# A change to a kernel

A Trainium2 kernel in Tile. Each change is traced through the code before it is run; then its result is given, and at the end why.

## The inputs

From the reference program:

~~~python
D_MODEL = 2048
BATCH = 1
SEQ = 256
DEPTH = 2
GRID_W = 64
CTX_LEN = 256
EPS = 1e-6
NA_HEADS = 16
NA_HEAD_DIM = 128
NA_WIDTH = NA_HEADS * NA_HEAD_DIM
NA_KH = 8
NA_KW = 16
SSD_HEAD_DIM = 64
SSD_WIDTH = D_MODEL
SSD_HEADS = SSD_WIDTH // SSD_HEAD_DIM
SSD_GROUPS = 8
SSD_HPG = SSD_HEADS // SSD_GROUPS
SSD_STATE = 128
SSD_CONV = 5
SSD_CHUNK = 128
SSD_XBC = SSD_WIDTH + 2 * SSD_GROUPS * SSD_STATE
SC_WIDTH = D_MODEL
SC_CONV = 3
MIX_WIDTH = NA_WIDTH + SSD_WIDTH
COL_Q = 0
COL_GATE_A = COL_Q + NA_WIDTH
COL_Z = COL_GATE_A + NA_WIDTH
COL_K = COL_Z + SSD_WIDTH
COL_V = COL_K + NA_WIDTH
COL_XBC = COL_V + NA_WIDTH
COL_DT = COL_XBC + SSD_XBC
EVEN_IN = COL_DT + 2 * SSD_HEADS
ODD_IN = 4 * SC_WIDTH
N_EVEN = (DEPTH + 1) // 2
N_ODD = DEPTH // 2
kernel_name = 'hybrid_natten_ssd_shortconv_dit'
_drawn_inputs = setup_inputs
def setup_inputs(seed: int = 0) -> dict:
    key = jax.random.key(seed)
    ks = jax.random.split(key, 21)
    nrm = jax.random.normal
    dt0 = jnp.exp(jax.random.uniform(ks[11], (N_EVEN, 2, SSD_HEADS), minval=float(np.log(1e-3)), maxval=float(np.log(1e-1))))
    return {
        'x': nrm(ks[0], (BATCH, SEQ, D_MODEL), jnp.float32),
        'c': nrm(ks[1], (BATCH, D_MODEL), jnp.float32),
        'ctx': nrm(ks[2], (BATCH, CTX_LEN, D_MODEL), jnp.float32),
        'c_ctx': nrm(ks[3], (D_MODEL,), jnp.float32),
        'ada_w': nrm(ks[4], (DEPTH, D_MODEL, 3 * D_MODEL), jnp.float32) * (0.5 * D_MODEL ** -0.5),
        'ada_b': nrm(ks[5], (DEPTH, 3 * D_MODEL), jnp.float32) * 0.02,
        'norm_g': 1.0 + 0.05 * nrm(ks[6], (DEPTH, D_MODEL), jnp.float32),
        'na_ssd_w_in': nrm(ks[7], (N_EVEN, D_MODEL, EVEN_IN), jnp.float32) * D_MODEL ** -0.5,
        'ssd_conv_w': nrm(ks[8], (N_EVEN, SSD_CONV, SSD_XBC), jnp.float32) * SSD_CONV ** -0.5,
        'ssd_conv_b': nrm(ks[9], (N_EVEN, SSD_XBC), jnp.float32) * 0.02,
        'ssd_a_log': jnp.log(jax.random.uniform(ks[10], (N_EVEN, 2, SSD_HEADS), minval=1.0, maxval=16.0)),
        'ssd_dt_bias': dt0 + jnp.log(-jnp.expm1(-dt0)),
        'ssd_d': 1.0 + 0.1 * nrm(ks[12], (N_EVEN, SSD_HEADS), jnp.float32),
        'ssd_norm_g': 1.0 + 0.05 * nrm(ks[13], (N_EVEN, SSD_WIDTH), jnp.float32),
        'q_norm_g': 1.0 + 0.05 * nrm(ks[14], (N_EVEN, NA_HEAD_DIM), jnp.float32),
        'k_norm_g': 1.0 + 0.05 * nrm(ks[15], (N_EVEN, NA_HEAD_DIM), jnp.float32),
        'na_rpb': nrm(ks[16], (N_EVEN, NA_HEADS, 2 * NA_KH - 1, 2 * NA_KW - 1), jnp.float32) * 0.1,
        'na_ssd_w_out': nrm(ks[17], (N_EVEN, MIX_WIDTH, D_MODEL), jnp.float32) * MIX_WIDTH ** -0.5,
        'sc_w_in': nrm(ks[18], (N_ODD, D_MODEL, ODD_IN), jnp.float32) * D_MODEL ** -0.5,
        'sc_conv_w': nrm(ks[19], (N_ODD, SC_CONV, SC_WIDTH), jnp.float32) * SC_CONV ** -0.5,
        'sc_w_out': nrm(ks[20], (N_ODD, SC_WIDTH, D_MODEL), jnp.float32) * SC_WIDTH ** -0.5,
    }
def setup_inputs(seed=0):
    import zlib
    import numpy as np
    out = dict(_drawn_inputs(seed))
    spreads = {}
    factors = {'ctx': 3.036,
     'ssd_conv_b': 8.0,
     'ssd_d': 7.602,
     'ssd_norm_g': 4.706,
     'q_norm_g': 8.0,
     'k_norm_g': 8.0,
     'na_rpb': 64.0}
    for name, (base, spread) in spreads.items():
        noise = np.random.default_rng([zlib.crc32(name.encode()), seed]).standard_normal(out[name].shape)
        drawn = base * np.exp(spread * noise) if base else spread * noise
        out[name] = jnp.asarray(drawn.astype(out[name].dtype))
    for name, factor in factors.items():
        out[name] = (out[name] * factor).astype(out[name].dtype)
    return out
~~~

## The kernel

This version passes the check below. Parts that the changes do not touch are left out, as marked.

~~~python
from collections import defaultdict, deque
from contextlib import ExitStack
import concourse.bass as bass
import concourse.tile as tile
from concourse import mybir
from concourse._compat import with_exitstack
F32 = mybir.dt.float32
F32R = mybir.dt.float32r
AF = mybir.ActivationFunctionType
ALU = mybir.AluOpType
AX = mybir.AxisListType
D = 2048
KB = 16
EPS = 1e-6
COL_Q, COL_G, COL_Z, COL_K, COL_V, COL_X = 0, 2048, 4096, 6144, 8192, 10240
COL_B, COL_C, COL_DT = 12288, 13312, 14336
# ... lines 17 to 60 left out
                return n / 1.2 + 3, 190
            if ins[0].dtype == F32R:
                return 9 + 0.434 * n, 190
            return 2 * max(55, n / 1.2) * (0.27 if cols == 32 else 0.52 if cols == 64 else 1) + (80 if cols < 128 else 0), 190
        if e == "DVE":
            if op == "Memset":
                return n * 0.26 + 60, 90
            if op in ("Reciprocal", "TensorReduce"):
                return n * 1.04 + 70, 90
            if len([a for a in ins if self.size(a) >= n]) >= 2 or op == "ISA" or self.psum(ins):
                return n * 1.22 + 70, 90
            return n * 0.6 + 130, 90
        if e == "ACT":
            return n * 0.85 + 150 + (200 if len(outs) > 1 else 0), 100
        if e == "POOL":
            return (n * 186 if n < 70 else n * 2.4) + 150, 60
        return 60, 0
    @staticmethod
    def psum(aps):
        return any(a.tensor.name.startswith("bank") for a in aps)
    def add(self, b):
        i = b.ins
        e, op = self.NAMES[str(i.engine).split(".")[-1]], i.opcode
        ins = [x.bass_ap for x in i.ins if hasattr(x, "bass_ap")]
        outs = [x.bass_ap for x in i.outs if hasattr(x, "bass_ap")]
        ki, ko = [k for a in ins for k in self.keys(a)], [k for a in outs for k in self.keys(a)]
        s = self.t[e]
        for k in ki:
            s = max(s, self.w[k] + 60)
        for k in ko:
            s = max(s, 0.0 if e == "PE" else self.w[k] + 60, self.r[k] + 60)
        if op == "DMACopy":
            n = 4
            for _, c in outs[0].ap:
                n *= c
            self.t[e] = s + 450
            if e == "SP":
                self.dma = max(self.dma, s + 1000) + n / self.RATE
                done = free = self.dma + 1000
            else:
                done = free = max(self.dma, s + 1000) + n / self.RATE + 2500
        else:
            d, lat = self.cost(e, op, i, ins, outs)
            if e == "DVE" and not self.psum(ins + outs) and self.pool[0] <= s < self.pool[1]:
                s = self.pool[1]
            if e == "POOL":
                self.pool = (s, s + d)
            self.t[e] = s + d
            free, done = s + d, s + d + lat
        for k in ki:
            self.r[k] = max(self.r[k], free)
            self.last[k[0]] = max(self.last[k[0]], free)
        for k in ko:
            self.w[k] = done
            self.last[k[0]] = max(self.last[k[0]], done)
        return b
class Task:
    def __init__(self, gen, tmps=0, halves=0, late=0):
        self.gen, self.tmps, self.halves, self.late, self.cond, self.on = gen, tmps, halves, late, None, False
@with_exitstack
def kernel_body(ctx: ExitStack, tc, x, cx, ada0, w0, adaT, w_in, w_out, sc_in, sc_out, rpb, small, const,
                       strict, rows, scr, out):
    nc = tc.nc
    PS = bass.MemoryType.PSUM
    sb = ctx.enter_context(tc.tile_pool(name="sb", bufs=1))
    pj = ctx.enter_context(tc.tile_pool(name="pj", bufs=1, space=PS))
    dr = ctx.enter_context(tc.tile_pool(name="dr", bufs=1, space=bass.MemoryType.DRAM))
    ctx.enter_context(tc.manual_schedule())
    V, S, G, T, DMA = nc.vector, nc.scalar, nc.gpsimd, nc.tensor, nc.sync
    DMA2 = nc.scalar
    plan = Plan()
    E = plan.add
    def st(shape, tag, dt=F32, name=None):
        return sb.tile(list(shape), dt, tag=tag, name=name or tag, bufs=1)
    def drt(shape, name):
        return dr.tile(list(shape), F32, name="dram_" + name)
    GEM = (range(0, 16), range(16, 48), range(48, 64))
    NTMP, NHALF, NRAW, NW = 9, 8, 5, 3
    free_t = [st([128, 512], f"tmp{k}") for k in range(NTMP)]
    free_h = [st([128, 256], f"half{k}") for k in range(NHALF)]
    free_b = [pj.tile([128, 512], F32, tag=f"bank{k}", name=f"bank{k}", bufs=1) for k in range(8)]
    free_r = [st([128, 1024], f"raw{k}") for k in range(NRAW)]
# ... lines 143 to 149 stand in the diff
    xrow.append(st([128, D], "KL", name="x1"))
    more.append(st([128, 1024], "QL", name="rawL"))
    sz, xtm, yi = st([128, 4, 256], "sz"), st([128, 2, 512], "xtm"), st([128, 4, 256], "yi")
    PTs = st([128, 2, 4, 256], "PT")
    PT = [PTs[:, k] for k in range(2)]
    spare = [t.rearrange("p a b -> p (a b)") for t in (PT[0], PT[1])]
    free_r += spare
    once = [t.rearrange("p a b -> p (a b)") for t in (xtm, yi)]
    free_r += once
    spare_names = {t.tensor.name for t in spare + more}
    once_names = {t.tensor.name for t in once}
    def take(pool):
        b = min(pool, key=lambda a: plan.last[a.tensor.name])
        pool[:] = [a for a in pool if a is not b]
        return b
    tmp, half, raw_ = (lambda: take(free_t)), (lambda: take(free_h)), (lambda: take(free_r))
    two = lambda ap: ap.rearrange("p (a b) -> p a b", a=2)
    four = lambda ap: ap.rearrange("p (a b) -> p a b", a=4)
    bits = {}
    def mm(o, l, r, start, stop):
        if start:
            bits[o.tensor.name] = o.shape[0] == 128 and o.shape[-1] == 512
        E(T.matmul(o, l, r, start=start, stop=stop, skip_group_check=True))
    def turn(o, i):
        k = i.shape[0]
        bits[o.tensor.name] = False
        E(T.transpose(o, i, ident if k == 128 else ident[:k, :k]))
    urgent, side, back = [], [], []
    got = set()
    HOR = ((urgent, 4500.0), (side, 2500.0), (back, 1500.0))
    budget = [NTMP, NHALF]
    reserve = [0]
    def spawn(q, gen, tmps=0, halves=0, late=0):
        q.append(Task(gen, tmps, halves, late))
    def cap(task, tmps, halves):
        budget[0] += task.tmps - tmps
        budget[1] += task.halves - halves
        task.tmps, task.halves = tmps, halves
    def begin(task):
        if task.on:
            return True
        if task.tmps > budget[0] or task.halves > budget[1]:
            return False
        budget[0] -= task.tmps
        budget[1] -= task.halves
        task.on = True
        run(None, task)
        return True
    def run(q, task):
        while True:
            try:
                task.cond = next(task.gen)
            except StopIteration:
                cap(task, 0, 0)
                task.cond = "end"
                return
            if task.cond[0] != "cap":
                return
            cap(task, *task.cond[1:])
    def grow(task):
        _, t, h = task.cond
        if t - task.tmps > budget[0] or h - task.halves > budget[1]:
            return False
        cap(task, t, h)
        return True
    def may(task, hor, isurg):
        eng, aps, nb = task.cond
        if eng == "if":
            return aps()
        if eng == "grow":
            return grow(task)
        if nb and len(free_b) < nb + (0 if isurg else reserve[0]):
            return False
        if eng == "DVE":
            lows_try()
        now, t = plan.t["PE"], plan.t["ACT" if eng == "AQ" else eng]
        rdy = plan.ready(aps)
        if eng == "AQ":
            return t <= now + hor and rdy <= t
        if hor < 2000 and nb and sorted(plan.last[b.tensor.name] for b in free_b)[nb - 1] + 3000 > now:
# ... lines 230 to 242 left out
    def pump():
        splits_try()
        again = True
        while again:
            again = False
            for q, hor in HOR[:2] if hold[0] else HOR:
                for task in list(q):
# ... lines 250 to 254 left out
                    if may(task, hor, q is urgent):
# ... lines 256 to 262 left out
    def force(ok, qs=(urgent, side)):
        pump()
        while not ok():
            best = None
            for q in qs:
                for task in list(q):
# ... lines 269 to 282 left out
                    if best is None or when_ < best[0]:
                        best = (when_, q, task)
            if best is None:
                raise RuntimeError("nothing to emit: " + str([(k, t.on, t.cond if t.cond is None else t.cond[0],
# ... lines 287 to 291 left out
            sweep(best[1])
            pump()
    def banks(n):
        force(lambda: len(free_b) >= n)
        return [take(free_b) for _ in range(n)]
    def bank(*full_):
        if not full_:
            return take(free_b)
        b = min(free_b, key=lambda a: (bits.get(a.tensor.name) is not full_[0], plan.last[a.tensor.name]))
        free_b[:] = [a for a in free_b if a is not b]
        return b
    def give(pool, *bs):
        pool.extend(bs)
    W_ = lambda eng, *aps, nb=0: (eng, aps, nb)
    when = lambda f: ("if", f, 0)
    sm = st([128, NSMALL], "small")
    E(DMA2.dma_start(sm[:, :NFIRST], small[:, :NFIRST]))
    cs_ = st([128, NCONST], "const")
    E(DMA2.dma_start(cs_[:, :CFIRST], const[:, :CFIRST]))
    P_ = lambda n: sm[:, _off[n][0]:_off[n][1]]
    C_ = lambda n: cs_[:, _coff[n][0]:_coff[n][1]]
    ident, strip, mask, mid, mhalf = C_("ident"), C_("strip"), C_("mask"), C_("mid"), C_("mhalf")
    U, ONES, L = strip[:, 0:128], strip[:, 128:256], strip[:, 256:384]
    loads, wq = deque(), deque()
    pos = dict(load=0, split=0, use=0)
    RAW, HL = {}, {}
    onload = {}
    later = deque()
    DOTS, WHOLE = (3, 4, 5, 6, 7), ()
    static = [True]
    gate = [False]
    started = [False]
    ngem = [0]
    def issue():
        while (loads or later) and (free_r or (loads and callable(loads[0]))):
            if loads and loads[0] is None:
                if not gate[0]:
                    return
                loads.popleft()
                continue
            if loads and callable(loads[0]):
                loads.popleft()()
                continue
            if later and (not loads or (ngem[0] < loads[0][7] and len(RAW) - ngem[0] >= 5 - loads[0][7])):
                kind, key, w, r0, nb, c0, n = later.popleft()
                ngem[0] += 1
            elif loads:
                kind, key, w, r0, nb, c0, n, _ = loads.popleft()
            else:
                return
            raw = raw_()
            v = raw[:, :nb * n].rearrange("p (b c) -> p b c", b=nb)
            if w is ada0 or w is w0 or w is adaT:
                E(DMA.dma_start(raw, w[r0]))
            else:
                E(DMA.dma_start(v, w[r0:r0 + nb * 128, c0:c0 + n].rearrange("(b p) c -> p b c", p=128)))
            RAW[key] = (raw, v)
    nw = [0]
    room = [2]
    def weight(w, r0, nb, c0, n):
        loads.append(("w", nw[0], w, r0, nb, c0, n, room[0]))
        nw[0] += 1
    lows = deque()
    free_w, in_use = deque(range(NW)), deque()
    def place():
        in_use.append(free_w.popleft())
        return in_use[-1]
    def split():
        k = pos["split"]
        raw, v = RAW.pop(k)
        nb, n = v.shape[1], v.shape[2]
        w = place()
        if n == 64:
            while lows:
                low_part()
            W = WH[w].rearrange("p (b c) -> p b c", b=nb)
            E(S.copy(W[:, :, :64], v))
            E(V.tensor_tensor(out=W[:, :, 64:], in0=v, in1=W[:, :, :64].bitcast(F32), op=ALU.subtract))
            HL[k] = (W, None)
            pos["split"] += 1
# ... lines 372 to 378 stand in the diff
        pos["split"] += 1
    def low_part():
        k, H, Lo, v, raw = lows.popleft()
        E(V.tensor_tensor(out=Lo, in0=v, in1=H.bitcast(F32), op=ALU.subtract))
        HL[k] = (H, Lo)
        give_raw(raw)
        issue()
    def lows_try():
        while lows and not hold[0] and plan.ready([lows[0][1]]) <= max(plan.t["PE"], plan.t["DVE"]) + 200:
            low_part()
    def cast_half(b):
        if not b:
            place()
            pos["split"] += 1
        raw, v = RAW[0]
        E((S.copy, V.tensor_copy)[b](WH[0].rearrange("p (b c) -> p b c", b=2)[:, b], v[:, b]))
    def low_half0(b):
        raw, v = RAW[0]
        H, Lo = (w[0].rearrange("p (b c) -> p b c", b=2) for w in (WH, WL))
        E(V.tensor_tensor(out=Lo[:, b], in0=v[:, b], in1=H[:, b].bitcast(F32), op=ALU.subtract))
        if b:
            RAW.pop(0)
            give_raw(raw)
            issue()
    def splits_try():
        if hold[0] or static[0]:
            return
        lows_try()
        while free_w and pos["split"] in RAW:
            if plan.ready([RAW[pos["split"]][1]]) > max(plan.t["PE"], plan.t["ACT"]) + 300:
                return
            split()
            lows_try()
    def use(ahead=0):
        k = pos["use"] + ahead
        while pos["split"] <= k:
            while pos["split"] not in RAW:
                issue()
                if pos["split"] not in RAW:
                    force(lambda: pos["split"] in RAW, (urgent, side, back))
            split()
        while k not in HL:
            low_part()
        splits_try()
        return HL.pop(k)
    def used():
        pos["use"] += 1
        w = in_use.popleft()
        if w is not None:
            free_w.append(w)
        splits_try()
    def q_ada(j, *parts):
        for part in range(2):
            if parts and part not in parts:
                continue
            for q in range(4):
                if part and j in DOTS:
                    loads.append(("a", ("dot", j, q), ada0, 8 * j + 4 + q, 1, 0, 1024, 2))
                elif j in DOTS and q > 1:
                    loads.append(("a", ("dot", j, 2 + q), ada0, 8 * j + q, 1, 0, 1024, 2))
                else:
                    loads.append(("a", ("ada", j, part, q), ada0, 8 * j + 4 * part + q, 4, 0, 256, 2))
    def q_proj(w, c0, nc_, rows=D):
# ... lines 442 to 449 stand in the diff
            free_r.append(raw)
    def later_loads():
        started[0] = True
        free_r[:] = [a for a in free_r if a.tensor.name not in spare_names]
        for q, blocks in enumerate(GEM):
            for h in range(2):
                for m in blocks:
                    later.append(("g", ("gem", m, h), adaT, 2 * m + h, 1, 0, 1024))
    CX = lambda a: COL_X + a * 512
    CK, CV, CQ, CG = (lambda a: COL_K + a * 512), (lambda a: COL_V + a * 512), (lambda a: a * 512), (lambda a: COL_G + a * 512)
    cpad = st([128, KB, 32], "Btm", name="cpad")
    zero = tmp()
    E(V.memset(zero, 0.0))
    E(V.memset(cpad, 0.0))
    cth = st([128, 32], "cth")
    E(S.activation(cth, sm[:, 0:32], AF.Tanh, scale=0.5))
    E(V.scalar_tensor_tensor(out=cth, in0=cth, scalar=1.0, in1=sm[:, 0:32], op0=ALU.add, op1=ALU.mult))
    csil = st([128, 32], "csil")
    E(V.tensor_scalar(out=csil, in0=cth, scalar1=0.5, scalar2=None, op0=ALU.mult))
    E(V.tensor_copy(cpad[:, :, 0], csil[:, 0:16]))
    E(V.tensor_copy(cpad[:, :, 1], csil[:, 16:32]))
    def w_seg(j, *cs):
        for c in cs:
            weight(w0, 4 * j + (CK, CV, CQ, CX).index(c), 2, 0, 512)
    q_ada(0)
    w_seg(0, CK, CV)
    loads.append(None)
    loads.append(lambda: x_load(2))
    w_seg(0, CQ)
    loads.append(lambda: x_load(3))
    w_seg(0, CX)
    weight(w_in, 0, 2, COL_B, 256)
    q_ada(1)
    NAMES = {j: "KVQXB" if j == 7 else "XVQBK" if j % 2 == 0 else "KVQBX" for j in range(1, 8)}
    def q_w(j, i):
        key = NAMES[j][i]
        if key == "B":
            weight(w_in, j * 256, 2, COL_B, 256)
        else:
            w_seg(j, dict(K=CK, V=CV, Q=CQ, X=CX)[key])
    def q_dot(j, *qs):
        for q in qs:
            if j in DOTS:
                loads.append(("a", ("dot", j, q), ada0, 8 * j + 4 + q, 1, 0, 1024, 2))
    def q_rowsA(j):
        for q in (2, 3, 0, 1)[:4 if j in WHOLE else 2]:
            loads.append(("a", ("dot", j, 2 + q if q > 1 else 6 + q), ada0, 8 * j + q, 1, 0, 1024, 2))
    def q_ada2(j):
        for q in range(0 if j in WHOLE else 2):
            loads.append(("a", ("ada", j, 0, q), ada0, 8 * j + q, 4, 0, 256, 2))
    q_w(1, 0)
    q_w(1, 1)
    for j in range(1, 7):
        q_w(j, 2)
        if j + 1 in DOTS:
            q_ada2(j + 1)
            q_dot(j + 1, 2)
            q_dot(j + 1, 3)
        else:
            q_ada(j + 1)
        q_w(j, 3)
        if j + 1 in DOTS:
            q_rowsA(j + 1)
        q_w(j, 4)
        if j == 3:
            loads.append(lambda: E(DMA.dma_start(sm[:, NFIRST:], small[:, NFIRST:])))
            loads.append(lambda: E(DMA.dma_start(cs_[:, CFIRST:], const[:, CFIRST:])))
        q_w(j + 1, 0)
        q_dot(j + 2, 0)
        q_w(j + 1, 1)
        q_dot(j + 2, 1)
    for i in (2, 3, 4):
        q_w(7, i)
    loads.append(later_loads)
    order = list(range(0, 6)) + list(range(8, 16)) + [6, 7]
    ssd_cols = lambda s: [(w_in, COL_B + s * 256, 256), (w_in, COL_C + s * 256, 256), (w_in, COL_X + s * 512, 512),
                          (w_in, COL_Z + s * 512, 512)]
    q_proj(w_in, CG(0), 512)
    for r0 in (0, 1024):
        weight(w_in, r0, 8, COL_DT, 64)
    for j_ in ssd_cols(0)[1::2]:
        q_proj(*j_)
    for a in range(1, 4):
        qk = [(w_in, CQ(a), 512), (w_in, CK(a), 512)]
        gv = [(w_in, CG(a), 512), (w_in, CV(a), 512)][::-1 if a in () else 1]
        for j_ in qk + gv + ssd_cols(a) if a < 3 else qk + ssd_cols(a) + gv:
            q_proj(*j_)
    for ns in ((0, 512), (1024,), (1536,)):
        for ip in order:
            for c0 in ns:
                room[0] = 1
                weight(w_out, ip * 256, 2, c0, 512)
# ... lines 542 to 614 left out
    def chunk(kb0, kind, ps, first, last, lhs=None):
        H, Lo = use()
        nb = H.shape[1]
        for j in range(nb):
            kb = kb0 + j
            aH, aL = (hH[kb], hL[kb]) if lhs is None else lhs(kb)
# ... lines 621 to 748 left out
        H, Lo = use()
# ... lines 750 to 754 left out
        H, Lo = use()
# ... lines 756 to 814 left out
    def cast(i):
        if pos["split"] <= i:
            assert pos["split"] == i and free_w and i in RAW, (i, pos, list(free_w), sorted(k for k in RAW if type(k) is int))
# ... lines 818 to 830 left out
    def block(j):
# ... lines 832 to 844 left out
        after = defaultdict(list)
# ... lines 846 to 872 left out
        for s_, (key, t) in enumerate(run_):
# ... lines 874 to 882 left out
            if key in "KVX":
                if not first:
                    ps = carry.pop(0)
                elif waiting.get((j, s_)) is not None:
# ... lines 887 to 910 left out
            out_s = s_ < 13 and ps is not None
# ... lines 912 to 932 left out
    def first():
# ... lines 934 to 947 left out
        def high(kb, c):
            if hH[kb] is None:
# ... lines 950 to 957 left out
        def lows_(kb, c):
            if hL[kb] is None:
# ... lines 960 to 1038 left out
        def k_lat(k, term):
            for t in range(2):
                if k == 0 and term == 0:
                    box["K", t] = bank()
                H, Lo = (w[0].rearrange("p (b c) -> p b c", b=2) for w in (WH, WL))
# ... lines 1044 to 1048 left out
        def high_terms(key, t):
# ... lines 1050 to 1052 left out
            H = WH[k_].rearrange("p (b c) -> p b c", b=2)
# ... lines 1054 to 1057 left out
        def low_terms(key, t):
            k_ = "KVQ".index(key)
            Lo = WL[k_].rearrange("p (b c) -> p b c", b=2)
# ... lines 1061 to 1104 left out
        def ctx_high(t, k):
            tt = slice(t * 128, (t + 1) * 128)
            for key in "KV":
                if k == 0:
                    box[key, t] = bank()
                for w in (WH, WL):
                    mm(box[key, t], hH[k][:, tt], w["KV".index(key)].rearrange("p (b c) -> p b c", b=2)[:, k],
                       k == 0 and w is WH, False)
        def ctx_low(t, k):
            tt = slice(t * 128, (t + 1) * 128)
            for key in "KV":
                mm(box[key, t], hL[k][:, tt], WH["KV".index(key)].rearrange("p (b c) -> p b c", b=2)[:, k], False, k == 1)
# ... lines 1117 to 1119 left out
        def free_kv():
            for k in range(3):
# ... lines 1122 to 1124 left out
                if w is not None:
# ... lines 1126 to 1266 left out
    written = set()
# ... lines 1268 to 1365 left out
    def head_gen(a, h):
# ... lines 1367 to 1420 left out
        def of(pt, sl, n):
            if sl is None:
# ... lines 1423 to 1716 left out
    def group_gen(s, gi):
# ... lines 1718 to 1772 left out
        py = bank()
        for b in range(2):
            for c in range(2):
                for hh in range(2):
                    c0 = (2 * gi + b) * 128 + hh * 64
                    mm(py[64 * hh:64 * hh + 64, b * 256 + c * 128:b * 256 + (c + 1) * 128], xtm[:, c, c0:c0 + 64],
# ... lines 1779 to 1855 left out
    for k in range(2):
        W, _ = use()
# ... lines 1858 to 1892 left out
    def mix_gen(ip):
        pair = (2 * ip, 2 * ip + 1)
        yield when(lambda: all(i in written or mH[i] is not None for i in pair) and free_rows[0] > (2 * ip + 1) % 16)
        pair = [i for i in pair if mH[i] is None]
# ... lines 1897 to 1920 left out
    passed = set()
    at = [0]
    def res_gen(k, c0, ps):
        cols = slice(c0, c0 + 512)
# ... lines 1925 to 2097 left out
    for ns in ((0, 512), (1024,), (1536,)):
        pss = [banks(2) for n in ns]
        for ip in range(16):
# ... lines 2101 to 2106 left out
            force(lambda: mH[2 * order[ip] + 1] is not None)
            hold[0] = len(passed) == 3 and ip >= NTAIL
            if hold[0]:
                if ip > NTAIL:
                    continue
                force(lambda: all(mH[2 * order[q] + 1] is not None for q in range(NTAIL, 16)))
# ... lines 2113 to 2137 left out
        if len(ns) == 2:
            force(lambda: attn[0] == 32 and not side)
            x1 += [st([128, D], "KT", name="x1a"), st([128, D], "Vt", name="x1b")]
            for H, Lo in ((KL[:, 0:2], KL[:, 2:4]), (QT, QL), (st([128, 4, 256], "gt", F32R, name="wH5"), st([128, 4, 256], "sz", F32R, name="wL5"))):
                free_w.append(len(WH))
                WH.append(H.rearrange("p a b -> p (a b)"))
                WL.append(Lo.rearrange("p a b -> p (a b)"))
# ... lines 2145 to 2239 left out
    for i in range(4):
        for part, gen in ((1, cg_gen), (2, hv_gen), (3, gg_gen), (0, bg_gen)):
            ps = banks(2)
            kb0 = 0
            if i == 0 and part == 1:
                kb0 = 8
                ws = []
                for t in range(2):
                    for kb in range(8):
# ... lines 2249 to 2253 left out
                        for a_, w_ in ((0, H), (0, Lo), (1, H)):
                            mm(ps[t], h1[kb][a_][:, tt], w_[:, kb % 2], kb == 0 and a_ == 0 and w_ is H, False)
# ... lines 2256 to 2263 left out
    def fin_gen(n, ps):
# ... lines 2265 to 2269 left out
        for t, c0, c1 in ((0, 0, 512), (1, 0, 512)) if n < 3 else LAST:
            o = os_[t]
            c = slice(c0, c1)
# ... lines 2273 to 2277 left out
            E(V.tensor_tensor(out=o[:, c], in0=o[:, c], in1=x1[t][:, n * 512 + c0:n * 512 + c1], op=ALU.add))
            yield W_("SP", o[:, c])
            E(DMA.dma_start(out[t * 128:(t + 1) * 128, n * 512 + c0:n * 512 + c1], o[:, c]))
# ... lines 2281 to 2283 left out
    for n in range(4):
# ... lines 2285 to 2287 left out
        for kb in range(0, KB if n < 3 else KB - 6, 2):
            force(lambda: y2[kb + 1] is not None)
# ... lines 2290 to 2292 left out
    for t, c0, c1 in LAST:
        for q, (H, Lo) in enumerate(ws):
            for b in range(2):
                hl = y2[KB - 6 + 2 * q + b]
                for a_, w_ in ((0, H), (0, Lo), (1, H)):
                    mm(ps[t][:, c0:c1], hl[:, a_, t * 128:(t + 1) * 128], w_[:, b, c0:c1], False, q == 2 and b == 1 and a_ == 1)
# ... lines 2299 to 2302 left out
_INS = ['x', 'cx', 'ada0', 'w0', 'adaT', 'w_in', 'w_out', 'sc_in', 'sc_out', 'rpb', 'small', 'const', 'strict', 'rows', 'scr']
def kernel(**inputs):
# ... lines 2305 to 2336 left out
    w0 = np.stack([f('na_ssd_w_in')[0][j * 256:j * 256 + 256, c:c + 512].reshape(2, 128, 512).transpose(1, 0, 2)
                   for j in range(8) for c in (COL_K, COL_V, COL_Q, COL_X)]).reshape(32, 128, 1024)
    for j in (3, 4, 5, 6, 7):
        for q in range(2):
            c0 = 2048 + j * 256 + q * 128
            ada0[8 * j + 2 + q] = f('ada_w')[0][1024:, c0:c0 + 128].T
        for q in range(4):
            k0, c0 = (q % 2) * 1024, j * 256 + (q // 2) * 128
            ada0[8 * j + 4 + q] = f('ada_w')[0][k0:k0 + 1024, c0:c0 + 128].T
    adaT = np.concatenate([f('ada_w')[0][:, 4096:], f('ada_w')[1]], axis=1).reshape(2, 1024, 64, 128).transpose(2, 0, 3, 1)
    adaT = adaT.reshape(128, 128, 1024)
    arr = {
        'x': f('x')[0], 'cx': f('ctx')[0], 'ada0': ada0, 'w0': w0, 'adaT': adaT, 'w_in': f('na_ssd_w_in')[0],
# ... lines 2350 to 2364 left out
~~~

## The check

Each version is built for the chip and then run in the instruction-level simulator with its race detector on. The run must end, and the outputs must be finite and agree with the reference within bounds. A version can fail by a data race, a semaphore race, a deadlock, NaN or inf, wrong values, a read of memory that it has not written, or a refusal by the build. The simulator fills memory that was never written with NaN and refuses most reads of bytes that still belong to an earlier tile. Tile gives a tile its slot at its first write; tiles of one tag take their slots in the order in which the code first writes them, while other ready work may be reordered; a deadlock over slots is found when the kernel is built. The race detector takes semaphore waits and drains, with what follows from them, as order. Queue order serves between TensorE's matmuls and transposes, except in the row-tile case below; on another engine it does not order a compute instruction's write after an earlier compute instruction's read, whatever the distance. It also counts as data races, when nothing orders them, two engines on one PSUM bank and 32-partition quadrant, reads included; two matmuls from different row tiles of one tiling mode into one bank and quadrant; and two Pool instructions in which different Q7 cores both read or both write the same 16 partitions, the cores being counted from each operand's start partition. A wait on an engine's compute instruction covers its earlier compute instructions. Most reads of SBUF or PSUM bytes last written under another tensor's name are refused, padding included.

## Change 1, to the kernel above

~~~diff
--- before.py
+++ after.py
@@ -143,7 +143,6 @@
     places = [st([128, 2112], f"w{k}", F32R) for k in range(NW)]
     WH = [t[:, :1024] for t in places]
     WL = [t[:, 1024:2048] for t in places]
-    shifted = set()
     xrow = [st([128, D], "KT", name="x0")]
     more = [st([128, 1024], "QT", name="rawQ")]
     Vt, gt = st([128, 4, 512], "Vt"), st([128, 4, 256], "gt")
@@ -372,7 +371,7 @@
             give_raw(raw)
             issue()
             return
-        H, Lo = (places[w][:, 16:1040], places[w][:, 1040:2064]) if k in shifted else (WH[w], WL[w])
+        H, Lo = (places[w][:, 16:1040], places[w][:, 1040:2064]) if k and w < NW else (WH[w], WL[w])
         H, Lo = (t[:, :nb * n].rearrange("p (b c) -> p b c", b=nb) for t in (H, Lo))
         E(S.copy(H, v))
         lows.append((k, H, Lo, v, raw))
@@ -442,8 +441,6 @@
         room[0] = 2 if w is w_in and c0 >= COL_K else 1
         nb = 1024 // nc_
         for r0 in range(0, rows, nb * 128):
-            if w is w_in and (COL_G <= c0 < COL_K or COL_C <= c0 < COL_DT):
-                shifted.add(nw[0])
             weight(w, r0, nb, c0, nc_)
     def give_raw(raw):
         if raw.tensor.name not in once_names and not (started[0] and raw.tensor.name in spare_names):
~~~

### Trace

1. The diff by hunk.
- Hunk 1 deletes the set `shifted`. `places` (3 tiles of [128, 2112] F32R), `WH[w]` (columns 0:1024) and `WL[w]` (1024:2048) stay.
- Hunk 2 changes the choice of `H, Lo` in `split()`. Columns 16:1040 and 1040:2064 of `places[w]` are now taken whenever `k and w < NW`, no longer when `k in shifted`.
- Hunk 3 removes the fill of `shifted` in `q_proj`. No pool, tag, PSUM bank or semaphore is named.

2. Are the new slices legal? 2064 is at most 2112. Each slice holds 1024 columns, and `nb * n` is 2*512, 4*256 or 2*256, so 1024 at most. The offset of 16 elements is 64 bytes, so element alignment holds. H ends at 1040, where Lo starts, so there is no overlap. For w >= NW, after `free_w.append(len(WH))`, the condition is false and `WH[w]`, `WL[w]` serve, so `places[3]` is never indexed. This place is sound.

3. Does a name dangle? `shifted` appears in its definition, in `split()` and in `q_proj`. All three go, and no other printed line names it.

4. Which weights move? The old fill was guarded by `w is w_in` and column ranges G, Z, C. The `w0` weights, queued by `w_seg` through `weight`, were never shifted. In load order, K of block 0 has k=0, V has k=1, Q has k=2, X has k=3, and B has k=4. Now every k >= 1 in slots 0 to 2 is shifted, so V and Q of block 0 move as well.

5. Do consumers take the address from `split()`? `chunk` does `H, Lo = use()`, and `use` returns `HL.pop(k)`, filled by `low_part` from the same tuple. For such a consumer the shift is invisible. The n == 64 branch writes `WH[w]` and puts that view in `HL`, which is also consistent.

6. Do other consumers compute the address themselves? In `first()`, yes. `high_terms` has `H = WH[k_].rearrange(...)`. `low_terms` has `k_ = "KVQ".index(key)` and `Lo = WL[k_]...`. `ctx_high` reads `w["KV".index(key)]` for w in (WH, WL), and `ctx_low` reads `WH["KV".index(key)]`. These are fixed slots 0, 1, 2 at the unshifted columns.

7. Slot 0, k=0: `cast_half(0)` calls `place()`, which pops 0, and writes `WH[0]`. `low_half0` writes `WL[0]`. `k_lat` reads `w[0]` of the same lists. The writes and reads agree, and `split()` is not involved.

8. Slot 1, k=1: the next `place()` pops 1. The printed head of `cast(i)` asserts `pos["split"] == i and free_w and i in RAW`, which are the preconditions of `split()`; its remaining lines are left out. `split()` is the only printed writer for a nonzero k. With it, w=1, k=1 gives H = `places[1][:, 16:1040]` and Lo = `places[1][:, 1040:2064]`. Slot 2 with k=2 is the same.

9. What does `ctx_high(t, 0)` read for key "V"? `WH[1]` with b=0 is columns 0:512 of `places[1]`. Columns 16:512 hold the high part of weight columns 0 to 495, displaced by 16. Who writes columns 0:16 before that? Slot 1 has had no earlier tenant, since `free_w` starts as 0, 1, 2. The n == 64 split, which writes from column 0, comes with `COL_DT`, long after. No printed memset touches `places`. So 16 fp32 words per partition are read unwritten.

10. The rest of the slot: `WL[1]` is 1024:2048, whose first 16 columns hold the tail of H, so the low terms are wrong too. `high_terms("Q", t)` on `WH[2]` meets the same unwritten 0:16. The tile framework orders the overlapping accesses, but ordering does not supply missing bytes.

11. Is there a race or deadlock first? The slices lie in one tile whose accesses are tracked, the slot counts and `in_use` do not change, and the emission order is as before. Nothing is added on any queue.

12. Weighing. The certain fault on every schedule is the fixed `WH[1]`/`WH[2]` read over a slot whose first 16 columns nothing has written. It is met in the first block, ahead of any wrong value at the output. The remaining doubt is the unprinted body of `cast`, if it wrote `WH[i]` itself. The forecast is a refused read of never-written memory.

Verdict before the run: it reads memory that it has not written, or goes out of bounds (chance of passing: 7 in 100).

### Result

The version read memory that it had not written, or went out of bounds.

~~~text
RuntimeError: Attempt to read data for sbuf tensor w1_96 (id: 29) accessed memory that's partially uninitialized
~~~

## Trying a fix

Step 9 found it: `w1_96` is the tile of `places[1]`, whose columns 0:16 `ctx_high` reads through `WH[1]`. Step 10 names the same slip for Q. Weights 0, 1 and 2 need the plain columns their fixed readers use; `k` in hunk 2 must become `k > 2`.

~~~diff
--- before.py
+++ after.py
@@ -372,5 +372,5 @@
             issue()
             return
-        H, Lo = (places[w][:, 16:1040], places[w][:, 1040:2064]) if k and w < NW else (WH[w], WL[w])
+        H, Lo = (places[w][:, 16:1040], places[w][:, 1040:2064]) if k > 2 and w < NW else (WH[w], WL[w])
         H, Lo = (t[:, :nb * n].rearrange("p (b c) -> p b c", b=nb) for t in (H, Lo))
         E(S.copy(H, v))
~~~

With `k > 2`, V and Q of block 0 fill `WH[1]`, `WL[1]`, `WH[2]` and `WL[2]` exactly where `ctx_high`, `ctx_low`, `high_terms` and `low_terms` read. Weights from 3 on stay shifted, so the derived rule without the set survives. No slot, count or instruction is added. The remaining risk is a left-out line that reads a later weight, such as X of block 0, through `WH` instead of `use()`; the printed fixed readers name only K, V and Q. Chance of passing: 85 in 100.

The patched version passed the check.

The run bears out the cause: with V and Q of block 0 on plain columns the refusal is gone. It cures the fault and adds no order, but gives up the shift for those two weights. The forecast's "Weights from 3 on stay shifted" is too wide: n == 64 units and slots from `NW` up use plain columns. Giving the fixed readers in `first()` shifted views of slots 1 and 2 was another place. The patched version was not run on a chip.

## Why change 1 failed

The deciding rule comes from the code: writer and reader must agree on the columns of each unit. The refusal of unwritten bytes is the checker's. The kernel before change 1 was protected because `q_proj` alone filled `shifted`, and the units read at fixed columns do not come from it.

A chip would be harmed too: the matmuls would take 16 stale columns and weights displaced by 16. That run was not made.

The trace in hindsight. The forecast was right, by the real cause. Step 9 decided it, resting on steps 6 and 8. Step 4 is false in "every k >= 1 in slots 0 to 2 is shifted": units with n == 64 take the earlier branch of `split()`, write `WH[w]` and return, so the two `COL_DT` units are not shifted. Step 5 names that branch. Step 8 is too wide where it calls `split()` the only printed writer for a nonzero `k`: `low_part` writes `Lo`, at the columns that `split()` chose, so its conclusion stands. Step 8 rested on the left-out remainder of `cast(i)`; the error on `w1` is what a `split()` write there predicts, and the pass after a patch to that one line of `split()` settles the doubt in its favour. The second fault, of step 10, low terms read beside where Lo stood, is absent from the patched version, since V and Q of block 0 are written through `WL` again.

To carry over. When a change moves where a producer writes inside a tile, list every reader that reaches the tile through a fixed view instead of through the view handed on, and compare column ranges for each unit that such a reader takes.
